# Conv im2col halo width, its copy schedule, branch-merge step order, post-mix norm order and Pool setup memsets

A Trainium2 kernel in raw Bass for eight cores, reviewed for correctness before it was run.

## The reference

~~~python
import math
import jax, jax.numpy as jnp
from jax import lax
import numpy as np
D_MODEL = 1024
BATCH = 4
SEQ = 4096
DEPTH = 1
N_META = 16
CONV_WIDTH = D_MODEL
CONV_KERNEL = 31
POOL_WIDTH = D_MODEL
POOL_WINDOWS = (2, 4, 8, 16)
N_POOL_GROUPS = len(POOL_WINDOWS)
POOL_GROUP_DIM = POOL_WIDTH // N_POOL_GROUPS
N_BRANCHES = 2
D_FF = int(math.ceil(8 * D_MODEL / 3 / 256) * 256)
D_IN = 2 * CONV_WIDTH + POOL_WIDTH + N_BRANCHES * D_MODEL
RMS_EPS = 1e-6
LN_EPS = 1e-5
kernel_name = "hybrid_conv_pool_gated_encoder_block"
def rms_norm(x, g):
    xf = x.astype(jnp.float32)
    y = xf * lax.rsqrt(jnp.mean(xf * xf, axis=-1, keepdims=True) + RMS_EPS)
    return (y * g.astype(jnp.float32)).astype(x.dtype)
def layer_norm(x, g, b):
    xf = x.astype(jnp.float32)
    mu = jnp.mean(xf, axis=-1, keepdims=True)
    xc = xf - mu
    var = jnp.mean(xc * xc, axis=-1, keepdims=True)
    y = xc * lax.rsqrt(var + LN_EPS)
    return (y * g.astype(jnp.float32) + b.astype(jnp.float32)).astype(x.dtype)
def conformer_conv(a_val, a_gate, w_dw, b_dw, ln_g, ln_b, w_conv_out):
    a = a_val * jax.nn.sigmoid(a_gate)
    pad = CONV_KERNEL // 2
    a = lax.conv_general_dilated(
        a, w_dw[:, None, :].astype(a.dtype),
        window_strides=(1,), padding=[(pad, pad)],
        dimension_numbers=("NWC", "WIO", "NWC"),
        feature_group_count=a.shape[-1]) + b_dw
    a = jax.nn.silu(layer_norm(a, ln_g, ln_b))
    return a @ w_conv_out
def multi_scale_pool(p, w_pool, pool_scale, w_pool_out):
    B, T, C = p.shape
    pf = p.astype(jnp.float32)
    cs = jnp.concatenate([jnp.zeros((B, 1, C), jnp.float32), jnp.cumsum(pf, axis=1)], axis=1)
    t = jnp.arange(T)
    outs = []
    for k, w in enumerate(POOL_WINDOWS):
        left = w // 2
        right = w - 1 - left
        lo = jnp.clip(t - left, 0, T)
        hi = jnp.clip(t + right + 1, 0, T)
        sl = slice(k * POOL_GROUP_DIM, (k + 1) * POOL_GROUP_DIM)
        csg = cs[..., sl]
        s = jnp.take(csg, hi, axis=1) - jnp.take(csg, lo, axis=1)
        cnt = (hi - lo).astype(jnp.float32)[None, :, None]
        outs.append(s / cnt - pf[..., sl])
    m = jnp.stack(outs, axis=2).astype(p.dtype)
    m = jnp.einsum("btgc,gcd->btgd", m, w_pool).reshape(B, T, C)
    return (m * pool_scale) @ w_pool_out
def setup_inputs(seed: int = 0) -> dict:
    key = jax.random.key(seed)
    ks = jax.random.split(key, 24)
    f32 = jnp.float32
    L, D = DEPTH, D_MODEL
    def nrm(k, shape, fan_in):
        return jax.random.normal(k, shape, f32) * (fan_in ** -0.5)
    def gain(k, shape):
        return 1.0 + 0.05 * jax.random.normal(k, shape, f32)
    return {
        "x": jax.random.normal(ks[0], (BATCH, SEQ, D), f32),
        "meta_tokens": jax.random.normal(ks[1], (N_META, D), f32),
        "g_mix": gain(ks[2], (L, D)),
        "w_in": nrm(ks[3], (L, D, D_IN), D),
        "b_gate": 0.02 * jax.random.normal(ks[4], (L, N_BRANCHES * D), f32),
        "w_dw": nrm(ks[5], (L, CONV_KERNEL, CONV_WIDTH), CONV_KERNEL),
        "b_dw": 0.02 * jax.random.normal(ks[6], (L, CONV_WIDTH), f32),
        "ln_g": gain(ks[7], (L, CONV_WIDTH)),
        "ln_b": 0.02 * jax.random.normal(ks[8], (L, CONV_WIDTH), f32),
        "w_conv_out": nrm(ks[9], (L, CONV_WIDTH, D), CONV_WIDTH),
        "w_pool": nrm(ks[10], (L, N_POOL_GROUPS, POOL_GROUP_DIM, POOL_GROUP_DIM), POOL_GROUP_DIM),
        "pool_scale": gain(ks[11], (L, POOL_WIDTH)),
        "w_pool_out": nrm(ks[12], (L, POOL_WIDTH, D), POOL_WIDTH),
        "w_o": nrm(ks[13], (L, D, D), D),
        "g_ffn": gain(ks[14], (L, D)),
        "w_ffn_gate": nrm(ks[15], (L, D, D_FF), D),
        "w_ffn_up": nrm(ks[16], (L, D, D_FF), D),
        "w_ffn_down": nrm(ks[17], (L, D_FF, D), D_FF),
        "g_final": gain(ks[18], (D,)),
    }
def reference(x, meta_tokens, g_mix, w_in, b_gate, w_dw, b_dw, ln_g, ln_b, w_conv_out,
              w_pool, pool_scale, w_pool_out, w_o, g_ffn, w_ffn_gate, w_ffn_up,
              w_ffn_down, g_final):
    B = x.shape[0]
    meta = jnp.broadcast_to(meta_tokens[None].astype(x.dtype), (B, N_META, D_MODEL))
    h = jnp.concatenate([meta, x], axis=1)
    c1 = CONV_WIDTH
    c2 = 2 * CONV_WIDTH
    c3 = c2 + POOL_WIDTH
    c4 = c3 + D_MODEL
    for l in range(DEPTH):
        u = rms_norm(h, g_mix[l])
        z = u @ w_in[l]
        gates = jax.nn.sigmoid(z[..., c3:] + b_gate[l])
        y_conv = conformer_conv(z[..., :c1], z[..., c1:c2], w_dw[l], b_dw[l],
                                ln_g[l], ln_b[l], w_conv_out[l])
        y_pool = multi_scale_pool(z[..., c2:c3], w_pool[l], pool_scale[l], w_pool_out[l])
        merged = gates[..., :D_MODEL] * y_conv + gates[..., D_MODEL:] * y_pool
        h = h + merged @ w_o[l]
        v = rms_norm(h, g_ffn[l])
        f = jax.nn.silu(v @ w_ffn_gate[l]) * (v @ w_ffn_up[l])
        h = h + f @ w_ffn_down[l]
    h = rms_norm(h, g_final)
    return h[:, N_META:, :]
~~~

## The kernel before

This version failed with a data race:

~~~text
RaceCondition: Serialization hazard (Pool instruction with Q7 core 6 writing SBUF partitions 96-111 then Pool instruction with Q7 core 0 writing SBUF partitions 96-111): the earlier instruction is Pool instruction #6 and engine Pool is only synchronized with Pool instructions through #4 when the current instruction issues; two Q7 cores both reading, or both writing, the same 16 SBUF partitions at the same time can corrupt data and hang the Pool engine (seen on trn2 hardware). Make the Pool engine wait for the earlier instruction's completion before it issues the current one.
Earlier instruction:
I-9686 :  PL Memset out=[dt.float32@nhalf_s_75_set:[[16, 128], [1, 16]]] mode=Const constant=3204448256  update:S[s_pool]++1
Current instruction:
I-9687 :  PL Memset out=[dt.bfloat16@rep0_105_set+406555:[[4224, 32], [1056, 4], [1, 5]]] mode=Const constant=0  update:S[s_pool]++1
~~~

~~~python
import numpy as np
import ml_dtypes
import concourse.bass as bass
import concourse.mybir as mybir
from concourse.bass_utils import run_bass_kernel_spmd
F32 = mybir.dt.float32
BF16 = mybir.dt.bfloat16
ALU = mybir.AluOpType
AF = mybir.ActivationFunctionType
D = 1024
KC = 8
SEQ = 4096
BATCH = 4
NMETA = 16
DFF = 2816
NFC = DFF // 128
NCORES = 8
TOK = 2048
TT = 1024
NT = TOK // TT
NB = TT // 512
HALO = 15
EXT = TT + 2 * HALO
EXTP = 1056
XROWS = TOK + 2 * HALO
WINS = (2, 4, 8, 16)
RMS_EPS = 1e-6
LN_EPS = 1e-5
GRAN = 64
PSUM_G0 = 10_000_000
RING = 20
STAGES = 4
UNIT = 1024
PC_BGA, PC_BGB, PC_BDW, PC_LNG, PC_LNB, PC_PSC, PC_WDW = 0, 8, 16, 24, 32, 40, 48
PC_COLS = 48 + KC * 32
P1_STEPS = ["v0", "v1", "p6", "p7", "v2", "c0", "w3", "p4", "v3", "c1", "p5", "v4", "c2", "w2", "p2",
            "v5", "c3", "p3", "v6", "c4", "w1", "v7", "c5", "p0", "p1", "c6", "c7", "w0"]
P2_STEPS = ["G0", "S", "G1", "P0", "P1", "Y0.0", "Y1.0", "G2", "Y0.1", "Y1.1", "P2"]
for _c in range(3, KC):
    P2_STEPS += [f"G{_c}", f"Y{_c - 1}.0", f"Y{_c - 1}.1", f"P{_c}"]
P2_STEPS += ["Y7.0", "Y7.1"]
def unit_order():
    names = []
    for st in P1_STEPS:
        c = st[1:]
        if st[0] == "v":
            names += [f"val{c}", f"gate{c}"]
        elif st[0] == "p":
            names.append(f"pool{c}")
        elif st[0] == "w":
            names.append(f"wp{c}")
    for st in P2_STEPS:
        c = st[1:].split(".")[0]
        if st[0] == "G":
            names += [f"gA{c}", f"gB{c}"]
        elif st[0] == "P":
            names.append(f"po{c}")
        elif st[0] == "Y" and f"co{c}" not in names:
            names.append(f"co{c}")
    names += [f"wo{k}" for k in range(KC)]
    for f in range(NFC):
        names += [f"fg{f}", f"fu{f}"]
    names += [f"fd{h}_{t}" for h in range(2) for t in range(NFC // 2)]
    return names
UNITS = unit_order()
NU = len(UNITS)
class Prod:
    def __init__(self, sem, inc):
        self.sem = sem
        self.inc = inc
        self.count = 0
class Rec(Prod):
    def __init__(self, name, sem, is_pe=False):
        super().__init__(sem, 1)
        self.name = name
        self.is_pe = is_pe
        self.ops = []
        self.waited = {}
class Sched:
    def __init__(self, nc):
        self.nc = nc
        self.bases = {}
        self.lw = {}
        self.rd = {}
        self.gcache = {}
    def gran(self, ap):
        name = ap.tensor.name
        if name not in self.bases:
            return ()
        key = (name, ap.offset, tuple(ap.ap), str(ap.dtype))
        g = self.gcache.get(key)
        if g is not None:
            return g
        base = self.bases[name]
        esz = mybir.dt.size(ap.dtype)
        dims = [(int(s), int(c)) for (s, c) in list(ap.ap)[1:]]
        if not dims:
            dims = [(1, 1)]
        ls, lc = dims[-1]
        outer = dims[:-1]
        span = ((lc - 1) * abs(ls) + 1) * esz if ls != 0 else esz
        offs = [int(ap.offset) * esz]
        for (s, c) in outer:
            if s == 0 or c == 1:
                continue
            offs = [o + i * s * esz for o in offs for i in range(c)]
        gs = set()
        for o in offs:
            lo = (base + o)
            hi = lo + span
            gs.update(range(lo // GRAN, (hi - 1) // GRAN + 1))
        g = frozenset(gs)
        self.gcache[key] = g
        return g
    def _deps(self, rg, wg, prod, val):
        deps = {}
        def upd(p, v):
            if deps.get(p, 0) < v:
                deps[p] = v
        lw, rd = self.lw, self.rd
        for g in rg:
            w = lw.get(g)
            if w is not None:
                upd(*w)
        for g in wg:
            w = lw.get(g)
            if w is not None:
                upd(*w)
            r = rd.get(g)
            if r:
                for p, v in r.items():
                    upd(p, v)
        for g in rg:
            r = rd.get(g)
            if r is None:
                rd[g] = {prod: val}
            else:
                r[prod] = val
        for g in wg:
            lw[g] = (prod, val)
            rd[g] = None
        return deps
    def _waits(self, rec, deps):
        for p, v in deps.items():
            if p is rec:
                if rec.is_pe:
                    continue
                assert v <= rec.count, "self-dependency on unsignaled op"
            if rec.waited.get(p, 0) >= v:
                continue
            rec.waited[p] = v
            rec.ops.append(("wait", p.sem, v))
    def _sets(self, reads, writes, xr, xw):
        rg = set(xr)
        for a in reads:
            rg.update(self.gran(a))
        wg = set(xw)
        for a in writes:
            wg.update(self.gran(a))
        return rg, wg
    def op(self, rec, fn, reads, writes, signal=True, xr=(), xw=()):
        rg, wg = self._sets(reads, writes, xr, xw)
        deps = self._deps(rg, wg, rec, rec.count + 1)
        self._waits(rec, deps)
        rec.ops.append(("ins", fn, signal))
        if signal:
            rec.count += 1
    def dma(self, rec, dsem, out_ap, in_ap, xr=(), xw=(), val=None):
        rg, wg = self._sets([in_ap], [out_ap], xr, xw)
        if val is None:
            val = dsem.count + 16
        deps = self._deps(rg, wg, dsem, val)
        self._waits(rec, deps)
        rec.ops.append(("dma", out_ap, in_ap, dsem.sem))
        dsem.count += 16
    def wait_prod(self, rec, prod):
        if prod.count > 0 and rec.waited.get(prod, 0) < prod.count:
            rec.waited[prod] = prod.count
            rec.ops.append(("wait", prod.sem, prod.count))
def replay(e, rec):
    for o in rec.ops:
        if o[0] == "wait":
            e.wait_ge(o[1], o[2])
        elif o[0] == "ins":
            r = o[1](e)
            if o[2]:
                r.then_inc(rec.sem, 1)
        else:
            e.dma_start(out=o[1], in_=o[2]).then_inc(o[3], 16)
def build_nc():
    nc = bass.Bass("TRN2", target_bir_lowering=False)
    S = Sched(nc)
    xe = nc.dram_tensor("xe", [XROWS, D], F32, kind="ExternalInput")
    wst = nc.dram_tensor("wst", [NU, 128, UNIT], F32, kind="ExternalInput")
    pc_d = nc.dram_tensor("pc", [128, PC_COLS], F32, kind="ExternalInput")
    gb_d = nc.dram_tensor("gb", [128, 3 * D], F32, kind="ExternalInput")
    id_d = nc.dram_tensor("ident", [128, 128], BF16, kind="ExternalInput")
    ic_d = nc.dram_tensor("invc", [128, 32], F32, kind="ExternalInput")
    em_d = nc.dram_tensor("emask", [128, 32], BF16, kind="ExternalInput")
    out_d = nc.dram_tensor("out", [TOK, D], F32, kind="ExternalOutput")
    base0 = (nc.sbuf_base + 63) // 64 * 64
    top = nc.sbuf_top
    def alloc_at(name, shape, dt, off):
        t = nc.alloc_sbuf_tensor_at(name, list(shape), dt, offset=off)
        S.bases[t.name] = off
        return t
    class Area:
        def __init__(self, start, end):
            self.cur = start
            self.end = end
        def get(self, name, shape, dt):
            size = int(np.prod(shape[1:])) * mybir.dt.size(dt)
            off = self.cur
            self.cur += (size + 63) // 64 * 64
            assert self.cur <= self.end, (name, self.cur, self.end)
            return alloc_at(name, shape, dt, off)
    fix = Area(base0, top)
    ring = [fix.get(f"wr{i}", [128, UNIT], BF16) for i in range(RING)]
    stage = [fix.get(f"wf{i}", [128, UNIT], F32) for i in range(STAGES)]
    uT = fix.get("uT", [128, KC, EXTP], BF16)
    cl = [fix.get(f"cl{i}", [128, 32, 32], BF16) for i in range(3)]
    gb = fix.get("gb_s", [128, 3, D], F32)
    pc = fix.get("pc_s", [128, PC_COLS], F32)
    ident = fix.get("ident_s", [128, 128], BF16)
    ones = fix.get("ones_s", [128, 128], F32)
    nhalf = fix.get("nhalf_s", [128, 16], F32)
    lnst = fix.get("lnst", [128, 32], F32)
    invc = fix.get("invc_s", [128, 32], F32)
    emask = fix.get("emask_s", [128, 32], BF16)
    NST = 12
    stats = fix.get("stats", [128, NST, 16], F32)
    tmp8 = fix.get("tmp8", [128, 16], F32)
    R0 = fix.cur
    ff = Area(R0, top)
    h1 = [ff.get(f"h1_{s}", [128, D], F32) for s in range(8)]
    vT = ff.get("vT", [128, KC, TT], BF16)
    f_start = ff.cur
    fT = ff.get("fT", [128, NFC, TT], BF16)
    f_end = ff.cur
    sgf = [ff.get(f"sgf{i}", [128, 512], F32) for i in range(2)]
    s_end = ff.cur
    xt = [ff.get(f"xt{i}", [128, D], F32) for i in range(3)]
    ub = [ff.get(f"ub{i}", [128, D], BF16) for i in range(2)]
    sqj = ff.get("sqj", [128, D], BF16)
    m0 = Area(R0, f_start)
    d_sb = m0.get("d_sb", [128, KC, NB, 512], F32)
    m2T = m0.get("m2T", [128, KC, TT], BF16)
    actT = alloc_at("actT", [128, KC, NB, 1024], BF16, R0)
    m1 = Area(f_start, f_end)
    aT = [m1.get(f"aT{i}", [128, EXTP], BF16) for i in range(3)]
    rep = [m1.get(f"rep{i}", [128, 4, EXTP], BF16) for i in range(2)]
    mT = [m1.get(f"mT{i}", [128, 2, TT], BF16) for i in range(2)]
    s1 = m1.get("s1", [128, EXTP], F32)
    s2 = m1.get("s2", [128, EXTP], F32)
    psb = m1.get("psb", [128, EXTP], F32)
    m1b = Area(f_end, s_end)
    sg = [m1b.get(f"sg{i}", [128, 512], F32) for i in range(2)]
    m1c = Area(s_end, s_end + 12288)
    acc_s = m1c.get("acc_s", [128, NB, 512], F32)
    acc_q = m1c.get("acc_q", [128, NB, 512], F32)
    sq = [m1c.get(f"sq{i}", [128, 512], F32) for i in range(2)]
    m2 = Area(f_start, s_end)
    mergedT = m2.get("mergedT", [128, KC, TT], BF16)
    sgA = [m2.get(f"sgA{i}", [128, 512], F32) for i in range(6)]
    sgB = [m2.get(f"sgB{i}", [128, 512], F32) for i in range(6)]
    tn = [m2.get(f"tn{i}", [128, 512], F32) for i in range(4)]
    psum = []
    for i in range(8):
        t = nc.alloc_psum_tensor(f"ps{i}", [128, 512], F32)
        S.bases[t.name] = PSUM_G0 * GRAN + i * 2048
        psum.append(t)
    psum_bf = [p.bitcast(BF16) for p in psum]
    bank = [0]
    def nb():
        b = bank[0]
        bank[0] = (b + 1) % 8
        return b
    def sem(name):
        return nc.alloc_semaphore(name)
    PE = Rec("pe", sem("s_pe"), is_pe=True)
    ACT = Rec("act", sem("s_act"))
    DVE = Rec("dve", sem("s_dve"))
    POOL = Rec("pool", sem("s_pool"))
    SP = Rec("sp", sem("s_sp"))
    gb_sem = [Prod(sem(f"d_gb{i}"), 16) for i in range(3)]
    cst = [Prod(sem(f"d_cst{i}"), 16) for i in range(4)]
    stage_sem = [Prod(sem(f"d_st{i}"), 16) for i in range(STAGES)]
    xt_sem = [Prod(sem(f"d_xt{i}"), 16) for i in range(3)]
    xh_sem = [Prod(sem(f"d_xh{i}"), 16) for i in range(8)]
    out_sem = [Prod(sem(f"d_out{i}"), 16) for i in range(8)]
    rep_sem = [Prod(sem(f"d_rep{i}"), 16) for i in range(2)]
    def pcc(col, c):
        return pc[:, col + c:col + c + 1]
    seq = [n for _ in range(NT) for n in range(NU)]
    wstate = {"next": 0, "li": 0, "freed": 0}
    def unit_cols(n):
        return 512 if UNITS[n].startswith("wp") else UNIT
    def load_next():
        li = wstate["next"]
        n = seq[li]
        w = unit_cols(n)
        st = li % STAGES
        S.dma(SP, stage_sem[st], stage[st][:, 0:w], wst.ap()[n][:, 0:w])
        o, i_ = ring[li % RING][:, 0:w], stage[st][:, 0:w]
        S.op(POOL, lambda e: e.tensor_copy(out=o, in_=i_), [i_], [o])
        wstate["next"] = li + 1
    def prefetch(limit=None):
        end = min(len(seq), wstate["freed"] + RING)
        if limit is not None:
            end = min(end, wstate["next"] + limit)
        while wstate["next"] < end:
            load_next()
    def take(name):
        li = wstate["li"]
        assert UNITS[seq[li]] == name, (UNITS[seq[li]], name)
        assert li < wstate["next"], name
        wstate["li"] = li + 1
        return ring[li % RING]
    def rel(k=1):
        wstate["freed"] += k
        prefetch()
    stat_i = [0]
    def stat_slot():
        i = stat_i[0]
        stat_i[0] = (i + 1) % NST
        return stats[:, i, :]
    def mm(out, lhsT, rhs, start, stop, signal):
        S.op(PE, lambda e: e.matmul(out, lhsT=lhsT, rhs=rhs, start=start, stop=stop),
             [lhsT, rhs], [out], signal=signal)
    def mm8(bk, w, rhs_of, n, cc=0):
        for k in range(KC):
            mm(psum[bk][:, 0:n], w[:, k * 128:(k + 1) * 128], rhs_of(k), k == 0, k == KC - 1, k == KC - 1)
    def rms_rstd(src, n):
        st = stat_slot()
        ms, rs, me = st[0:n, 0:1], st[0:n, 1:2], st[0:n, 2:3]
        S.op(ACT, lambda e: e.activation(out=sqj[0:n, :], in_=src, func=AF.Square, scale=1.0 / 32.0, accum_out=ms),
             [src], [sqj[0:n, :], ms])
        S.op(DVE, lambda e: e.tensor_scalar(out=me, in0=ms, scalar1=RMS_EPS, scalar2=None, op0=ALU.add), [ms], [me])
        S.op(POOL, lambda e: e.tensor_tensor(out=rs, in0=me, in1=nhalf[0:n, 0:1], op=ALU.pow), [me, nhalf[0:n, 0:1]], [rs])
        return rs
    def norm_chain(src, n, gidx, q):
        rs = rms_rstd(src, n)
        u = ub[q][0:n, :]
        g_ap = gb[0:n, gidx, :]
        S.op(DVE, lambda e: e.scalar_tensor_tensor(out=u, in0=src, scalar=rs, in1=g_ap, op0=ALU.mult, op1=ALU.mult),
             [src, rs, g_ap], [u])
    def norm_transpose(n, dstT, col0, q):
        b = nb()
        pb = psum_bf[b]
        idn = ident[0:n, 0:n]
        for k in range(KC):
            o = pb[:, k * 128:k * 128 + n]
            i_ = ub[q][0:n, k * 128:(k + 1) * 128]
            S.op(PE, lambda e, o=o, i_=i_: e.transpose(out=o, in_=i_, identity=idn), [i_, idn], [o],
                 signal=(k == KC - 1))
        src3 = pb[:].rearrange("p (k c) -> p k c", k=KC)[:, :, 0:n]
        dst3 = dstT[:, :, col0:col0 + n]
        S.op(ACT, lambda e: e.activation(out=dst3, in_=src3, func=AF.Copy), [src3], [dst3])
    SUBS = [(r, min(128, EXT - r)) for r in range(0, EXT, 128)]
    xbuf = {}
    def s0_load(i, idx):
        r, n = SUBS[idx]
        row0 = i * TT + r
        if i == 0 and idx < 8:
            buf, sm = h1[idx], xh_sem[idx]
        else:
            buf, sm = xt[idx % 3], xt_sem[idx % 3]
        xbuf[(i, idx)] = buf
        S.dma(SP, sm, buf[0:n, :], xe.ap()[row0:row0 + n, :])
    def s0_chain(i, idx):
        r, n = SUBS[idx]
        norm_chain(xbuf[(i, idx)][0:n, :], n, 0, idx % 2)
    def s0_transpose(i, idx):
        r, n = SUBS[idx]
        norm_transpose(n, uT, r, idx % 2)
    def make_cl(c):
        o = cl[c % 3][:]
        i0 = emask[:].unsqueeze(1).to_broadcast([128, 32, 32])
        w = pc[:, PC_WDW + c * 32:PC_WDW + (c + 1) * 32]
        i1 = w.unsqueeze(2).to_broadcast([128, 32, 32])
        S.op(POOL, lambda e: e.tensor_tensor(out=o, in0=i0, in1=i1, op=ALU.mult), [emask[:], w], [o])
    COLS = [(0, 352), (352, 352), (704, 350)]
    vg_w = {}
    def vg_block(c, bi):
        if bi == 0:
            vg_w[c] = (take(f"val{c}"), take(f"gate{c}"))
        wv, wg = vg_w[c]
        c0, n = COLS[bi]
        bv, bg = nb(), nb()
        mm8(bg, wg, lambda k: uT[:, k, c0:c0 + n], n)
        mm8(bv, wv, lambda k: uT[:, k, c0:c0 + n], n)
        sgo = sg[bi % 2][:, 0:n]
        pgi, pvi = psum[bg][:, 0:n], psum[bv][:, 0:n]
        ao = aT[c % 3][:, c0:c0 + n]
        S.op(ACT, lambda e: e.activation(out=sgo, in_=pgi, func=AF.Sigmoid), [pgi], [sgo])
        S.op(DVE, lambda e: e.tensor_tensor(out=ao, in0=pvi, in1=sgo, op=ALU.mult), [pvi, sgo], [ao])
    def im2col(c):
        st = c % 2
        tot = rep_sem[st].count + 16 * 16
        for s_ in range(4):
            ws = 1052 if s_ < 3 else 1051
            for j in range(4):
                o = rep[st][32 * s_:32 * s_ + 32, j, 0:ws]
                i_ = aT[c % 3][32 * j:32 * j + 32, s_:s_ + ws]
                S.dma(SP, rep_sem[st], o, i_, val=tot)
    def vg_done(c):
        rel(2)
        im2col(c)
    def conv(c):
        st = c % 2
        bia = pcc(PC_BDW, c)
        for b in range(NB):
            bc = nb()
            for q in range(8):
                for j in range(4):
                    o = psum[bc][32 * j:32 * j + 32, :]
                    lt = cl[c % 3][:, j * 8 + q, :]
                    r_ = rep[st][:, j, b * 512 + 4 * q:b * 512 + 4 * q + 512]
                    S.op(PE, lambda e, o=o, lt=lt, r_=r_, q=q, j=j: e.matmul(
                        o, lhsT=lt, rhs=r_, start=(q == 0), stop=(q == 7), tile_position=(0, 32 * j)),
                        [lt, r_], [o], signal=(q == 7 and j == 3))
            dso, pci = d_sb[:, c, b, :], psum[bc][:]
            S.op(ACT, lambda e, dso=dso, pci=pci: e.activation(out=dso, in_=pci, func=AF.Identity, bias=bia, scale=1.0),
                 [pci, bia], [dso])
            sqo = acc_q[:, b, :] if c == 0 else sq[b][:]
            S.op(ACT, lambda e, dso=dso, sqo=sqo: e.activation(out=sqo, in_=dso, func=AF.Square), [dso], [sqo])
            if c > 0:
                a_s, a_q = acc_s[:, b, :], acc_q[:, b, :]
                p_s = d_sb[:, 0, b, :] if c == 1 else a_s
                S.op(DVE, lambda e, a_s=a_s, p_s=p_s, dso=dso: e.tensor_tensor(out=a_s, in0=p_s, in1=dso, op=ALU.add),
                     [p_s, dso], [a_s])
                S.op(DVE, lambda e, a_q=a_q, sqo=sqo: e.tensor_tensor(out=a_q, in0=a_q, in1=sqo, op=ALU.add),
                     [a_q, sqo], [a_q])
        if c + 2 < KC:
            make_cl(c + 2)
    def poolcols(i, c):
        wp = take(f"pool{c}")
        for (c0, n) in COLS:
            bp = nb()
            mm8(bp, wp, lambda k: uT[:, k, c0:c0 + n], n)
            po, pi_ = psb[:, c0:c0 + n], psum[bp][:, 0:n]
            S.op(ACT, lambda e, po=po, pi_=pi_: e.activation(out=po, in_=pi_, func=AF.Copy), [pi_], [po])
        rel(1)
        g = c // 2
        w = WINS[g]
        srcb, width = psb, EXT
        step, tgl = 1, 0
        while step < w:
            dstb = (s1, s2)[tgl]
            nw = width - step
            a0, a1, do = srcb[:, 0:nw], srcb[:, step:step + nw], dstb[:, 0:nw]
            S.op(DVE, lambda e, do=do, a0=a0, a1=a1: e.tensor_tensor(out=do, in0=a0, in1=a1, op=ALU.add), [a0, a1], [do])
            srcb, width = dstb, nw
            step *= 2
            tgl ^= 1
        off = HALO - w // 2
        Sw, pm = srcb[:, off:off + TT], psb[:, HALO:HALO + TT]
        mt = mT[g % 2]
        mo = mt[:, c % 2, :]
        S.op(DVE, lambda e: e.scalar_tensor_tensor(out=mo, in0=Sw, scalar=1.0 / w, in1=pm, op0=ALU.mult, op1=ALU.subtract),
             [Sw, pm], [mo])
        if i == NT - 1:
            Sw8 = srcb[:, off + TT - 8:off + TT]
            ic8 = invc[:, g * 8:(g + 1) * 8]
            p8 = psb[:, HALO + TT - 8:HALO + TT]
            t8 = tmp8[:, 0:8]
            mo8 = mt[:, c % 2, TT - 8:TT]
            S.op(DVE, lambda e: e.tensor_tensor(out=t8, in0=Sw8, in1=ic8, op=ALU.mult), [Sw8, ic8], [t8])
            S.op(DVE, lambda e: e.tensor_tensor(out=mo8, in0=t8, in1=p8, op=ALU.subtract), [t8, p8], [mo8])
    def wpool(g):
        wpl = take(f"wp{g}")
        mt = mT[g % 2]
        for b in range(NB):
            for jo in range(2):
                c = 2 * g + jo
                bw = nb()
                for k in range(2):
                    mm(psum[bw][:], wpl[:, k * 256 + jo * 128:k * 256 + jo * 128 + 128], mt[:, k, b * 512:(b + 1) * 512],
                       k == 0, k == 1, k == 1)
                m2o, pwi, sc = m2T[:, c, b * 512:(b + 1) * 512], psum[bw][:], pcc(PC_PSC, c)
                S.op(ACT, lambda e, m2o=m2o, pwi=pwi, sc=sc: e.activation(out=m2o, in_=pwi, func=AF.Identity, scale=sc),
                     [pwi, sc], [m2o])
        rel(1)
    def ln_stats():
        bk = nb()
        psb8 = psum[bk]
        for w, acc in ((0, acc_s), (1, acc_q)):
            for j in range(8):
                o = psb8[:, w * 8 + j:w * 8 + j + 1]
                l_ = acc[:, j // 4, (j % 4) * 128:(j % 4) * 128 + 128]
                mm(o, l_, ones[:, 0:1], True, True, w == 1 and j == 7)
        mean8, msq8, rstd8 = lnst[:, 0:8], lnst[:, 8:16], lnst[:, 16:24]
        ps8, pq8 = psb8[:, 0:8], psb8[:, 8:16]
        S.op(DVE, lambda e: e.tensor_scalar(out=mean8, in0=ps8, scalar1=1.0 / D, scalar2=None, op0=ALU.mult), [ps8], [mean8])
        S.op(DVE, lambda e: e.tensor_tensor(out=msq8, in0=mean8, in1=mean8, op=ALU.mult), [mean8], [msq8])
        S.op(DVE, lambda e: e.scalar_tensor_tensor(out=msq8, in0=pq8, scalar=1.0 / D, in1=msq8, op0=ALU.mult, op1=ALU.subtract), [pq8, msq8], [msq8])
        S.op(DVE, lambda e: e.tensor_scalar(out=msq8, in0=msq8, scalar1=LN_EPS, scalar2=None, op0=ALU.add), [msq8], [msq8])
        S.op(POOL, lambda e: e.tensor_tensor(out=rstd8, in0=msq8, in1=nhalf[:, 0:8], op=ALU.pow), [msq8, nhalf[:]], [rstd8])
        for w, src in ((0, mean8), (1, rstd8)):
            for b in range(NB):
                dg = tn[w * 2 + b][:]
                o3 = dg.rearrange("p (j t) -> p j t", j=4)
                i0 = ident[:].unsqueeze(1).to_broadcast([128, 4, 128])
                s4 = src[:, b * 4:b * 4 + 4]
                i1 = s4.unsqueeze(2).to_broadcast([128, 4, 128])
                S.op(DVE, lambda e, o3=o3, i0=i0, i1=i1: e.tensor_tensor(out=o3, in0=i0, in1=i1, op=ALU.mult),
                     [ident[:], s4], [dg])
                bm = nb()
                mm(psum[bm][:], ones[:], dg, True, True, True)
                dst, pmi = (acc_s, acc_q)[w][:, b, :], psum[bm][:]
                S.op(ACT, lambda e, dst=dst, pmi=pmi: e.activation(out=dst, in_=pmi, func=AF.Copy), [pmi], [dst])
    ti = [0]
    def ln_norm(b):
        mean, rstd = acc_s[:, b, :], acc_q[:, b, :]
        for c in range(KC):
            t = tn[ti[0] % 4][:]
            ti[0] += 1
            dso, ao = d_sb[:, c, b, :], actT[:, c, b, 0:512]
            lg, lb = pcc(PC_LNG, c), pcc(PC_LNB, c)
            S.op(DVE, lambda e, t=t, dso=dso: e.tensor_tensor(out=t, in0=dso, in1=mean, op=ALU.subtract), [dso, mean], [t])
            S.op(DVE, lambda e, t=t: e.tensor_tensor(out=t, in0=t, in1=rstd, op=ALU.mult), [t, rstd], [t])
            S.op(ACT, lambda e, ao=ao, t=t, lg=lg, lb=lb: e.activation(out=ao, in_=t, func=AF.Silu, bias=lb, scale=lg),
                 [t, lg, lb], [ao])
    def gates(c):
        wa, wb = take(f"gA{c}"), take(f"gB{c}")
        for b in range(NB):
            c0 = HALO + b * 512
            for w, dst, col in ((wa, sgA, PC_BGA), (wb, sgB, PC_BGB)):
                bk = nb()
                mm8(bk, w, lambda k: uT[:, k, c0:c0 + 512], 512)
                o, p_, bia = dst[(c % 3) * 2 + b][:], psum[bk][:], pcc(col, c)
                S.op(ACT, lambda e, o=o, p_=p_, bia=bia: e.activation(out=o, in_=p_, func=AF.Sigmoid, bias=bia, scale=1.0),
                     [p_, bia], [o])
        rel(2)
    def pool_out(c):
        w = take(f"po{c}")
        for b in range(NB):
            bk = nb()
            mm8(bk, w, lambda k: m2T[:, k, b * 512:(b + 1) * 512], 512)
            t, p_ = sgB[(c % 3) * 2 + b][:], psum[bk][:]
            S.op(DVE, lambda e, t=t, p_=p_: e.tensor_tensor(out=t, in0=p_, in1=t, op=ALU.mult), [p_, t], [t])
        rel(1)
    co_w = {}
    def conv_out(c, b):
        if b == 0:
            co_w[c] = take(f"co{c}")
        w = co_w[c]
        bk = nb()
        mm8(bk, w, lambda k: actT[:, k, b, 0:512], 512)
        ta, tb, p_ = sgA[(c % 3) * 2 + b][:], sgB[(c % 3) * 2 + b][:], psum[bk][:]
        mo = mergedT[:, c, b * 512:(b + 1) * 512]
        S.op(DVE, lambda e: e.tensor_tensor(out=ta, in0=p_, in1=ta, op=ALU.mult), [p_, ta], [ta])
        S.op(DVE, lambda e: e.tensor_tensor(out=mo, in0=ta, in1=tb, op=ALU.add), [ta, tb], [mo])
    def xres_load(i, s):
        r0 = i * TT + HALO + s * 128
        S.dma(SP, xt_sem[s % 3], xt[s % 3][:], xe.ap()[r0:r0 + 128, :])
    def wo_tile(i, s, wos):
        for h in range(2):
            bo = nb()
            for k in range(KC):
                mm(psum[bo][:], mergedT[:, k, s * 128:(s + 1) * 128], wos[k][:, h * 512:(h + 1) * 512],
                   k == 0, k == KC - 1, k == KC - 1 or (h == 1 and s == 7))
            ho, xi, poi = h1[s][:, h * 512:(h + 1) * 512], xt[s % 3][:, h * 512:(h + 1) * 512], psum[bo][:]
            S.op(DVE, lambda e, ho=ho, xi=xi, poi=poi: e.tensor_tensor(out=ho, in0=poi, in1=xi, op=ALU.add), [poi, xi], [ho])
        if s + 3 < 8:
            xres_load(i, s + 3)
        norm_chain(h1[s][:], 128, 1, s % 2)
    ff_w = {}
    fi = [0]
    def ffn(f, b):
        if b == 0:
            ff_w[f] = (take(f"fg{f}"), take(f"fu{f}"))
        wg, wu = ff_w[f]
        bg, bu = nb(), nb()
        mm8(bg, wg, lambda k: vT[:, k, b * 512:(b + 1) * 512], 512)
        mm8(bu, wu, lambda k: vT[:, k, b * 512:(b + 1) * 512], 512)
        so, pgi, pui = sgf[fi[0] % 2][:], psum[bg][:], psum[bu][:]
        fi[0] += 1
        fo = fT[:, f, b * 512:(b + 1) * 512]
        S.op(ACT, lambda e: e.activation(out=so, in_=pgi, func=AF.Silu), [pgi], [so])
        S.op(DVE, lambda e: e.tensor_tensor(out=fo, in0=pui, in1=so, op=ALU.mult), [pui, so], [fo])
        if b == NB - 1:
            rel(2)
    def down(i, h):
        wd = []
        for s in range(8):
            bd = nb()
            for jf in range(NFC):
                t, j = jf // 2, jf % 2
                if s == 0 and j == 0:
                    wd.append(take(f"fd{h}_{t}"))
                last_use = s == 7 and j == 1
                mm(psum[bd][:], fT[:, jf, s * 128:(s + 1) * 128], wd[t][:, j * 512:(j + 1) * 512],
                   jf == 0, jf == NFC - 1, jf == NFC - 1 or last_use)
                if last_use:
                    rel(1)
            ho, pdi = h1[s][:, h * 512:(h + 1) * 512], psum[bd][:]
            S.op(DVE, lambda e, ho=ho, pdi=pdi: e.tensor_tensor(out=ho, in0=pdi, in1=ho, op=ALU.add), [pdi, ho], [ho])
            if h == 1:
                hs = h1[s][:]
                rs = rms_rstd(hs, 128)
                gf = gb[:, 2, :]
                S.op(DVE, lambda e, hs=hs, rs=rs: e.scalar_tensor_tensor(out=hs, in0=hs, scalar=rs, in1=gf,
                                                                         op0=ALU.mult, op1=ALU.mult), [hs, rs, gf], [hs])
                r0 = i * TT + s * 128
                S.dma(ACT, out_sem[s], out_d.ap()[r0:r0 + 128, :], hs)
    def run_p1(i, steps):
        for st in steps:
            k = int(st[1:])
            if st[0] == "v":
                for bi in range(3):
                    vg_block(k, bi)
                vg_done(k)
            elif st[0] == "p":
                poolcols(i, k)
            elif st[0] == "c":
                conv(k)
            else:
                wpool(k)
    s0_load(0, 0)
    S.dma(SP, gb_sem[0], gb[:, 0, :], gb_d.ap()[:, 0:D])
    S.dma(SP, cst[0], ident[:], id_d.ap())
    s0_load(0, 1)
    s0_load(0, 2)
    S.op(POOL, lambda e: e.memset(ones[:], 1.0), [], [ones[:]])
    S.op(POOL, lambda e: e.memset(nhalf[:], -0.5), [], [nhalf[:]])
    for r_ in rep:
        z = r_[96:128, :, 1051:EXTP]
        S.op(POOL, lambda e, z=z: e.memset(z, 0.0), [], [z])
    prefetch(2)
    S.dma(SP, cst[1], pc[:], pc_d.ap())
    S.dma(SP, cst[2], emask[:], em_d.ap())
    S.dma(SP, cst[3], invc[:], ic_d.ap())
    s0_load(0, 3)
    s0_load(0, 4)
    s0_load(0, 5)
    prefetch(2)
    s0_load(0, 6)
    s0_load(0, 7)
    s0_load(0, 8)
    make_cl(0)
    make_cl(1)
    prefetch()
    S.dma(SP, gb_sem[1], gb[:, 1, :], gb_d.ap()[:, D:2 * D])
    S.dma(SP, gb_sem[2], gb[:, 2, :], gb_d.ap()[:, 2 * D:3 * D])
    s0_chain(0, 0)
    for idx in range(9):
        if idx + 1 < 9:
            s0_chain(0, idx + 1)
        s0_transpose(0, idx)
        if idx % 3 == 2:
            vg_block(0, idx // 3)
            vg_block(1, idx // 3)
    for i in range(NT):
        if i == 0:
            vg_done(0)
            vg_done(1)
        else:
            make_cl(0)
            make_cl(1)
            run_p1(i, P1_STEPS[:2])
        run_p1(i, P1_STEPS[2:])
        for st in P2_STEPS:
            if st == "S":
                ln_stats()
                continue
            c = int(st[1])
            if st[0] == "G":
                gates(c)
                if c == 1:
                    ln_norm(0)
                    ln_norm(1)
                    for s in range(3):
                        xres_load(i, s)
            elif st[0] == "P":
                pool_out(c)
            else:
                conv_out(c, int(st[3]))
                if st[3] == "1":
                    rel(1)
        wos = [take(f"wo{k}") for k in range(KC)]
        for s in range(8):
            wo_tile(i, s, wos)
            if s >= 2:
                norm_transpose(128, vT, (s - 2) * 128, s % 2)
        rel(8)
        ffn(0, 0)
        norm_transpose(128, vT, 6 * 128, 0)
        ffn(1, 0)
        norm_transpose(128, vT, 7 * 128, 1)
        ffn(0, 1)
        ffn(1, 1)
        nxt = i + 1 < NT
        if nxt:
            s0_load(i + 1, 0)
            s0_load(i + 1, 1)
            s0_load(i + 1, 2)
            s0_chain(i + 1, 0)
        for f in range(2, NFC):
            ffn(f, 0)
            ffn(f, 1)
            idx = (f - 2) // 2
            if nxt and f % 2 == 1 and idx < 9:
                if idx + 1 < 9:
                    s0_chain(i + 1, idx + 1)
                s0_transpose(i + 1, idx)
                if idx + 3 < 9:
                    s0_load(i + 1, idx + 3)
        down(i, 0)
        down(i, 1)
    for q in range(8):
        S.wait_prod(ACT, out_sem[q])
    with nc.Block() as block:
        @block.tensor
        def _(e):
            replay(e, PE)
        @block.scalar
        def _(e):
            replay(e, ACT)
        @block.vector
        def _(e):
            replay(e, DVE)
        @block.gpsimd
        def _(e):
            replay(e, POOL)
        @block.sync
        def _(e):
            replay(e, SP)
    return nc
def _weight_units(inputs):
    f32 = np.float32
    def sl(w, c0):
        return np.asarray(w, f32)[0][:, c0:c0 + 128].reshape(KC, 128, 128).transpose(1, 0, 2).reshape(128, UNIT)
    where = {"val": ("w_in", 0), "gate": ("w_in", D), "pool": ("w_in", 2 * D), "gA": ("w_in", 3 * D), "gB": ("w_in", 4 * D),
             "po": ("w_pool_out", 0), "co": ("w_conv_out", 0), "fg": ("w_ffn_gate", 0), "fu": ("w_ffn_up", 0)}
    wst = np.zeros((NU, 128, UNIT), f32)
    for n, name in enumerate(UNITS):
        key = name.rstrip("0123456789")
        if name.startswith("fd"):
            h, t = (int(v) for v in name[2:].split("_"))
            rows = np.asarray(inputs["w_ffn_down"], f32)[0][256 * t:256 * t + 256, 512 * h:512 * h + 512]
            wst[n] = rows.reshape(2, 128, 512).transpose(1, 0, 2).reshape(128, UNIT)
            continue
        idx = int(name[len(key):])
        if key == "wp":
            wst[n, :, 0:512] = np.asarray(inputs["w_pool"], f32)[0][idx].reshape(2, 128, 256).transpose(1, 0, 2).reshape(128, 512)
        elif key == "wo":
            wst[n] = np.asarray(inputs["w_o"], f32)[0][128 * idx:128 * idx + 128]
        else:
            w, c0 = where[key]
            wst[n] = sl(inputs[w], c0 + 128 * idx)
    return wst
def _host_inputs(inputs):
    f32 = np.float32
    x = np.asarray(inputs["x"], f32)
    meta = np.asarray(inputs["meta_tokens"], f32)
    def fm(v):
        return np.ascontiguousarray(np.asarray(v, f32).reshape(KC, 128).T)
    pc = np.zeros((128, PC_COLS), f32)
    bg = np.asarray(inputs["b_gate"], f32)[0]
    pc[:, PC_BGA:PC_BGA + 8] = fm(bg[:D])
    pc[:, PC_BGB:PC_BGB + 8] = fm(bg[D:])
    pc[:, PC_BDW:PC_BDW + 8] = fm(inputs["b_dw"][0])
    pc[:, PC_LNG:PC_LNG + 8] = fm(inputs["ln_g"][0])
    pc[:, PC_LNB:PC_LNB + 8] = fm(inputs["ln_b"][0])
    pc[:, PC_PSC:PC_PSC + 8] = fm(inputs["pool_scale"][0])
    wdw = np.asarray(inputs["w_dw"], f32)[0]
    wpad = np.concatenate([wdw, np.zeros((1, D), f32)], 0)
    w6 = wpad.reshape(8, 4, KC, 4, 32)
    wrep = w6.transpose(1, 4, 2, 3, 0).reshape(128, KC * 4 * 8)
    pc[:, PC_WDW:] = wrep
    emask = np.zeros((128, 32), ml_dtypes.bfloat16)
    for s_ in range(4):
        emask[32 * s_ + np.arange(32), np.arange(32)] = 1
    gb = np.stack([np.asarray(inputs["g_mix"], f32)[0], np.asarray(inputs["g_ffn"], f32)[0],
                   np.asarray(inputs["g_final"], f32)], 0).reshape(1, 3 * D)
    gb = np.ascontiguousarray(np.broadcast_to(gb, (128, 3 * D)))
    ident = np.eye(128, dtype=ml_dtypes.bfloat16)
    T = SEQ + NMETA
    shared = {"wst": _weight_units(inputs), "pc": pc, "gb": gb, "ident": ident, "emask": emask}
    maps = []
    for core in range(NCORES):
        b, half = core // 2, core % 2
        xe = np.zeros((XROWS, D), f32)
        if half == 0:
            xe[0:HALO] = meta[NMETA - HALO:NMETA]
            xe[HALO:] = x[b, 0:TOK + HALO]
        else:
            xe[0:HALO + TOK] = x[b, TOK - HALO:SEQ]
        invc = np.zeros((128, 32), f32)
        for g, w in enumerate(WINS):
            left = w // 2
            right = w - 1 - left
            for jj in range(8):
                if half == 0:
                    cnt = w
                else:
                    t = T - 8 + jj
                    cnt = min(t + right + 1, T) - max(t - left, 0)
                invc[:, g * 8 + jj] = 1.0 / cnt
        m = dict(shared)
        m["xe"] = xe
        m["invc"] = invc
        maps.append(m)
    return maps
_NC_CACHE = {}
def kernel(**inputs):
    maps = _host_inputs(inputs)
    if "nc" not in _NC_CACHE:
        _NC_CACHE["nc"] = build_nc()
    nc = _NC_CACHE["nc"]
    res = run_bass_kernel_spmd(nc, maps, core_ids=list(range(NCORES)))
    out = np.empty((BATCH, SEQ, D), np.float32)
    for core in range(NCORES):
        b, half = core // 2, core % 2
        out[b, half * TOK:(half + 1) * TOK] = res.results[core]["out"]
    return out
~~~

## The change

The version removes the two small Pool memsets that started at partition 96. It does so by extending each token tile with one more halo row, so that all four shifted im2col copies have the same width (`REPW`) and no padding has to be cleared. It also reorders recorded work so that each buffer is consumed before it is refilled. The im2col copy for block c+2 follows conv c, the weight ring is released in the order it was taken, and the post-mix norm chain follows the transpose that frees its `ub` buffer.

~~~diff
--- before.py
+++ after.py
@@ -19,11 +19,12 @@
 TT = 1024
 NT = TOK // TT
 NB = TT // 512
 HALO = 15
-EXT = TT + 2 * HALO
+EXT = TT + 2 * HALO + 1
+REPW = EXT - 3
 EXTP = 1056
-XROWS = TOK + 2 * HALO
+XROWS = TOK + 2 * HALO + 1
 WINS = (2, 4, 8, 16)
 RMS_EPS = 1e-6
 LN_EPS = 1e-5
 GRAN = 64
@@ -34,9 +35,9 @@
 PC_BGA, PC_BGB, PC_BDW, PC_LNG, PC_LNB, PC_PSC, PC_WDW = 0, 8, 16, 24, 32, 40, 48
 PC_COLS = 48 + KC * 32
 P1_STEPS = ["v0", "v1", "p6", "p7", "v2", "c0", "w3", "p4", "v3", "c1", "p5", "v4", "c2", "w2", "p2",
             "v5", "c3", "p3", "v6", "c4", "w1", "v7", "c5", "p0", "p1", "c6", "c7", "w0"]
-P2_STEPS = ["G0", "S", "G1", "P0", "P1", "Y0.0", "Y1.0", "G2", "Y0.1", "Y1.1", "P2"]
+P2_STEPS = ["G0", "S", "G1", "P0", "P1", "G2", "P2", "Y0.0", "Y1.0", "Y0.1", "Y1.1"]
 for _c in range(3, KC):
     P2_STEPS += [f"G{_c}", f"Y{_c - 1}.0", f"Y{_c - 1}.1", f"P{_c}"]
 P2_STEPS += ["Y7.0", "Y7.1"]
 def unit_order():
@@ -378,9 +379,9 @@
         i0 = emask[:].unsqueeze(1).to_broadcast([128, 32, 32])
         w = pc[:, PC_WDW + c * 32:PC_WDW + (c + 1) * 32]
         i1 = w.unsqueeze(2).to_broadcast([128, 32, 32])
         S.op(POOL, lambda e: e.tensor_tensor(out=o, in0=i0, in1=i1, op=ALU.mult), [emask[:], w], [o])
-    COLS = [(0, 352), (352, 352), (704, 350)]
+    COLS = [(0, 352), (352, 352), (704, 351)]
     vg_w = {}
     def vg_block(c, bi):
         if bi == 0:
             vg_w[c] = (take(f"val{c}"), take(f"gate{c}"))
@@ -397,16 +398,16 @@
     def im2col(c):
         st = c % 2
         tot = rep_sem[st].count + 16 * 16
         for s_ in range(4):
-            ws = 1052 if s_ < 3 else 1051
             for j in range(4):
-                o = rep[st][32 * s_:32 * s_ + 32, j, 0:ws]
-                i_ = aT[c % 3][32 * j:32 * j + 32, s_:s_ + ws]
+                o = rep[st][32 * s_:32 * s_ + 32, j, 0:REPW]
+                i_ = aT[c % 3][32 * j:32 * j + 32, s_:s_ + REPW]
                 S.dma(SP, rep_sem[st], o, i_, val=tot)
     def vg_done(c):
         rel(2)
-        im2col(c)
+        if c < 2:
+            im2col(c)
     def conv(c):
         st = c % 2
         bia = pcc(PC_BDW, c)
         for b in range(NB):
@@ -432,8 +433,9 @@
                 S.op(DVE, lambda e, a_q=a_q, sqo=sqo: e.tensor_tensor(out=a_q, in0=a_q, in1=sqo, op=ALU.add),
                      [a_q, sqo], [a_q])
         if c + 2 < KC:
             make_cl(c + 2)
+            im2col(c + 2)
     def poolcols(i, c):
         wp = take(f"pool{c}")
         for (c0, n) in COLS:
             bp = nb()
@@ -563,9 +565,8 @@
             ho, xi, poi = h1[s][:, h * 512:(h + 1) * 512], xt[s % 3][:, h * 512:(h + 1) * 512], psum[bo][:]
             S.op(DVE, lambda e, ho=ho, xi=xi, poi=poi: e.tensor_tensor(out=ho, in0=poi, in1=xi, op=ALU.add), [poi, xi], [ho])
         if s + 3 < 8:
             xres_load(i, s + 3)
-        norm_chain(h1[s][:], 128, 1, s % 2)
     ff_w = {}
     fi = [0]
     def ffn(f, b):
         if b == 0:
@@ -623,11 +624,8 @@
     s0_load(0, 1)
     s0_load(0, 2)
     S.op(POOL, lambda e: e.memset(ones[:], 1.0), [], [ones[:]])
     S.op(POOL, lambda e: e.memset(nhalf[:], -0.5), [], [nhalf[:]])
-    for r_ in rep:
-        z = r_[96:128, :, 1051:EXTP]
-        S.op(POOL, lambda e, z=z: e.memset(z, 0.0), [], [z])
     prefetch(2)
     S.dma(SP, cst[1], pc[:], pc_d.ap())
     S.dma(SP, cst[2], emask[:], em_d.ap())
     S.dma(SP, cst[3], invc[:], ic_d.ap())
@@ -682,8 +680,9 @@
         for s in range(8):
             wo_tile(i, s, wos)
             if s >= 2:
                 norm_transpose(128, vT, (s - 2) * 128, s % 2)
+            norm_chain(h1[s][:], 128, 1, s % 2)
         rel(8)
         ffn(0, 0)
         norm_transpose(128, vT, 6 * 128, 0)
         ffn(1, 0)
@@ -783,9 +782,9 @@
         b, half = core // 2, core % 2
         xe = np.zeros((XROWS, D), f32)
         if half == 0:
             xe[0:HALO] = meta[NMETA - HALO:NMETA]
-            xe[HALO:] = x[b, 0:TOK + HALO]
+            xe[HALO:] = x[b, 0:TOK + HALO + 1]
         else:
             xe[0:HALO + TOK] = x[b, TOK - HALO:SEQ]
         invc = np.zeros((128, 32), f32)
         for g, w in enumerate(WINS):
~~~

## The check

The check is the build for the chip, then a run in the instruction-level simulator with its race detector on. The run must end, and the outputs must be finite and agree with the reference within bounds. The ways it can end:

A. it passes
B. a data race: two accesses to the same memory (SBUF, PSUM or DRAM) that nothing orders, a PSUM bank conflict among them
C. a semaphore race: a wait that different increments can meet, or an increment or clear that is not ordered with a wait and can change what the wait sees
D. deadlock or hang: instructions wait on each other for ever, whether the build finds the cycle, the simulator stops, or the run times out
E. NaN or inf turns up in an output or on the way
F. wrong values: finite, but they differ from the reference by more than the check allows
G. a read of memory that was never written or still holds another tile's data, or an access out of bounds
H. the build refuses the kernel: no space, an operand or instruction that the hardware rules do not allow, or a check of the builder such as low-precision accumulation
I. the chip stops the program with an error

## The review, before the run

**Pool hazard.** Both memsets on `r_[96:128, ...]` are gone. Every remaining Pool operand (`ones`, `nhalf`, ring copies, `make_cl`, the `pow` ops on `[0:n]`) starts at partition 0. Core k therefore always touches partitions 16k and up, and the reported overlap cannot recur.

**Widths.**
- EXT=1055 and REPW=1052. The s_=3 copy reads `aT` columns 3..1054, and COLS writes 704+351=1055 columns.
- Conv reads at most 512+28+512=1052 columns of `rep`, all written. Column 1055 of `uT` and `aT` is never read.
- Tile 1 reads rows up to 1024+1055=2079=XROWS. Half 0 fills 2064 rows from row 15. Half 1 leaves 16 zero rows, whose norm is 0·1000=0.
- Tap 31 has zero weight and meets finite data.

**Tracker and partition offsets.** The earlier error prints offset 406555=96·4224+1051, so `ap.offset` includes the partition. `gran` therefore maps `rep` slices with s_>0 and `aT` slices with j>0 to phantom addresses. This is the doubtful machinery.
- *Self-deadlock on `tot`:* the s_ slices sit 270336 bytes apart and the j slices occupy distinct 2112-byte ranges. `aT` phantoms start at f_start+67584, exactly where `sqj` ends, and stop below the `rep` phantoms. No DMA in a group waits for its own group's total.
- *RAW into conv:* the s_=0 slices carry `val=tot`, so PE waits for all 16 copies.
- *WAR on `rep`:* the four s_=0 copies wait for PE, and the other twelve follow on SP.
- *WAR on `aT`:* j=0 records `tot`, so DVE waits for every copy.
- *Conv PSUM:* the q=0, j=0 matmul waits for the bank's old reader, and j=1..3 follow on PE. Each j is its own quadrant, so its `start` clears only its own bits, as the Trainium skill's PSUM page says.

**im2col order.** v(c+2) precedes conv c for every c from 0 to 5. `rep[c%2]` is refilled only after conv c is recorded. `aT[c%3]` is rewritten by v(c+3), which always follows im2col(c).

**Semaphores.** A `rep_sem` group adds 256. The next group starts only after PE has waited for the previous total. Stage, `xt` and `out` semaphores have one DMA in flight each. Unsignalled PE ops are always closed by a signalled op before another engine can depend on them.

**Weight ring.** `rel` counts units in order. G2 and P2 now release before co0 and co1 are taken; Y0.1 and Y1.1 then release those two in order. `unit_order` derives from the same list, so the `take` names match. `sgA`/`sgB` index c%3 is reused by G3 after Y0, by G4 after Y1, and so on.

**Norm buffers.** `norm_transpose(s-2)` now precedes `norm_chain(s)` on the same `ub[s%2]`. Tiles 6 and 7 remain in `ub[0]` and `ub[1]` for the late transposes.

**Aliased SBUF.** `d_sb`/`h1`, `actT`/`d_sb`, `m2T`/`vT`, `xt`/`acc_*` and `fT`/`rep` are tracked by absolute bytes at partition 0. The recorded order consumes each before overwriting it. Layout sizes are unchanged, so space still fits.

**Least trust.** The last sub-tile is now n=31, so `e.transpose` writes an odd count of bf16 into PSUM. By the Trainium skill's PSUM page, transposes write in pairs and an odd count zeroes the next half-word. Each output starts at k·256 bytes, so the 31 elements land correctly. The zero goes to column k·128+31, which `[:, :, 0:n]` does not read. Only a builder rule against odd counts would bite.

**Numerics.** Matmuls are bf16 with fp32 accumulation, and the statistics and residual stay fp32. The last eight pool columns use `invc`. The variance gets LN_EPS before `pow`. The previous run stopped very early, so later code carries residual risk.

A 72%, B 8%, C 2%, D 3%, E 1%, F 5%, G 2%, H 6%, I 1%.

Forecast: A.

## The result

The version passed the check. It also gave the right result on a Trainium2 chip.

## Why

**The reported race.** The error paired the `nhalf` memset, whose core 6 wrote partitions 96-111, with a memset of 32 partitions from 96, whose core 0 wrote the same ones. Cores are thus dealt from an instruction's own first partition. Nothing ordered the two, because to the recorder `nhalf` and `rep` are different addresses. With the `r_[96:128, :, 1051:EXTP]` memsets gone, the other Pool operands all start at partition 0, so a block of 16 partitions always falls to the same core. Keeping one offset memset without a wait would have left the race.

**What the memsets had supplied.** Conv reads columns up to 512+28+511=1051 of `rep` in all four groups. The old s_=3 copy wrote only 1051 columns, so column 1051 came from the memset. Now `REPW`=1052 and that copy reads `aT` columns 3..1054.

The extra column must exist at every step:
- `COLS` ends at 704+351=1055, so `uT` is read and `aT` written through column 1054.
- `SUBS` ends with n=31, so `uT` is filled through column 1054.
- Tile 1's last sub-tile reads `xe` rows 2048..2078, and `XROWS` is 2079.

Leaving `COLS` at 350 would have left `aT` column 1054 unwritten. The zero weight of tap 31 does not help, since the s_=3 copy would still read that unwritten column. Leaving `XROWS` alone would have read one row past `xe`.

**`rep` and `aT` reuse.** The recorder orders accesses as they are recorded. `im2col(c + 2)` now follows the matmuls of `conv(c)`, so the refill of `rep[c%2]` waits for its readers. Under the old order v2 refilled `rep[0]` before c0 was recorded, so c0 would have convolved block 2's data (not run).

**Partition offsets in `gran`.** The printed offset 406555 is 96·4224+1051, so slices off partition 0 are booked at addresses that are not theirs. Three lines cover this:
- `val=tot` makes the partition-0 slices stand for all sixteen copies.
- `for s_ in range(4)` is outermost, so the four s_=0 copies wait first and the other twelve follow them on SP.
- The first matmul of a conv bank is j=0, whose booking is true, and PE order covers j=1..3.

Recording the running count instead of `tot` would have let PE read before the last copies landed.

**Weight ring.** `rel` frees units by count, in the order they were taken. With G2 and P2 ahead of Y0.0, `gA2`, `gB2` and `po2` are released before `co0` and `co1` are taken. In the old order G2's `rel(2)` fell while `co0` and `co1` were still needed, so new weights would have been recorded into their slots before Y0.1 (not run).

**`ub`.** `norm_transpose(128, vT, (s - 2) * 128, s % 2)` now precedes the `norm_chain` that refills the same `ub[s % 2]`. Tiles 6 and 7 remain for the two late transposes. The old order would have transposed tile s into the columns of tile s-2 (not run).

**Odd transpose.** The last sub-tile writes 31 bf16 values per block. A zeroed half-word beside them would fall on column k·128+31, which `[:, :, 0:n]` does not read. The build took it, and the chip result was right.

**Not settled.** The earlier run stopped near its start, so it demonstrates only the Pool hazard. That the reorderings were each necessary follows from reading the code. No run leaves one of them out.

## On a chip

A simulator pass leaves open whether the chip treats the odd 31-element transposes and the Pool cores as the model does; here the chip also gave the right result. For the transposes, the Trainium skill's PSUM page reports on hardware that an odd count zeroes the following half-word, and the copy that empties the bank does not read that place. How many chip runs there were, and on what inputs, is not shown.

## The review in hindsight

The forecast was right. The deciding step was "Every remaining Pool operand (`ones`, `nhalf`, ring copies, `make_cl`, the `pow` ops on `[0:n]`) starts at partition 0", joined to the count that every column of `rep` that conv reads is now written by a copy. The first closes the reported race, and the second closes the unwritten read that deleting the memsets could have opened.

It also drew from the error text that `ap.offset` includes the partition, and tested the dependency recorder with that in mind instead of trusting it. The `val=tot`, SP order and PE order arguments are what kept the chance of a race low.

The place it trusted least, the odd transpose, was worked through to the column that could be zeroed and did no harm. On the weight ring and the norm buffers it showed that the new order is sound but did not spell out what the old order would have read.

## What to carry to other kernels

When an initialising write is removed, recompute the highest column each reader touches and follow the replacement back through every producer to the input's row count; a zero weight does not excuse an unwritten operand. On Pool, compare the start partitions of instructions that no wait separates, since different cores may otherwise read or write the same partitions at the same time. Where a hand-made recorder orders accesses by address, check what it does with partition offsets, and check that each buffer's last reader is recorded before its refill.
